# A change to a kernel

A Trainium2 kernel in raw Bass. Each change is traced through the code before it is run; then its result is given, and at the end why.

## The inputs

From the reference program:

~~~python
D_MODEL = 2048
BATCH = 1
SEQ = 256
DEPTH = 1
CHUNK = 64
N_MIXERS = 4
CONV_KERNEL = 31
LN_EPS = 1e-5
RWKV_HEAD_DIM = 64
RWKV_HEADS = D_MODEL // RWKV_HEAD_DIM
DECAY_LORA = 96
AAA_LORA = 96
GATE_LORA = 256
GN_EPS = 64e-5
SHORT_KERNEL = 3
FOX_HEAD_DIM = 128
FOX_HEADS = D_MODEL // FOX_HEAD_DIM
Q_BLOCK = 128
D_FF = 4 * D_MODEL
RMS_EPS = 1e-6
D_MIX = D_MODEL
D_POOL = D_MIX // 2
POOL_WINDOWS = (2, 4, 8, 16)
N_POOL_GROUPS = len(POOL_WINDOWS)
POOL_GROUP = D_POOL // N_POOL_GROUPS
D_ATTN = D_MIX - D_POOL
N_HEADS = 8
HEAD_DIM = D_ATTN // N_HEADS
IDX_HEADS = 16
IDX_DIM = 64
INDEXER_SCALE = (IDX_HEADS * IDX_DIM) ** -0.5
MAX_TOPK = 256
N_BUCKETS = 32
MAX_DISTANCE = 128
PEER_HEADS = 8
PEER_KEYS = 128
N_EXPERTS = PEER_KEYS * PEER_KEYS
PEER_QDIM = 256
PEER_HALF = PEER_QDIM // 2
PEER_TOPK = 16
PEER_CHUNK = 128
ALPHA = (2 * DEPTH) ** 0.25
BETA = (8 * DEPTH) ** -0.25
NEG_INF = -1e30
D_IN = sum(SPLIT_SIZES)
_drawn_inputs = setup_inputs
def setup_inputs(seed=0):
    out = dict(first_inputs(seed))
    for name, value in second_inputs(seed + 1).items():
        if name != "x":
            out[name + "_2"] = value
    return out
def setup_inputs(seed=0):
    import zlib
    import numpy as np
    out = dict(_drawn_inputs(seed))
    spreads = {}
    factors = {'norm1_g': 3.041,
     'cc_b_in': 3.117,
     'cc_ln_g': 2.944,
     'cc_ln_b': 3.298,
     'ln2_b_2': 2.79,
     'norm2_g': 3.358,
     'cc_dw_b': 3.354,
     'cc_b_out': 3.996}
    for name, (base, spread) in spreads.items():
        noise = np.random.default_rng([zlib.crc32(name.encode()), seed]).standard_normal(out[name].shape)
        drawn = base * np.exp(spread * noise) if base else spread * noise
        out[name] = __import__('jax').numpy.asarray(drawn.astype(out[name].dtype))
    for name, factor in factors.items():
        out[name] = (out[name] * factor).astype(out[name].dtype)
    return out
~~~

## The kernel

This version passes the check below. Parts that the changes do not touch are left out, as marked.

~~~python
from contextlib import ExitStack
import concourse.bass as bass
from concourse import mybir
F32 = mybir.dt.float32
F32R = mybir.dt.float32r
U32 = mybir.dt.uint32
ACT = mybir.ActivationFunctionType
ALU = mybir.AluOpType
AX = mybir.AxisListType.X
P = 128
TOK = 256
NT = TOK // P
D = 2048
KT = D // P
D_FF = 4 * D
TAPS = 31
PAD = TAPS - 1
PE_TAPS, LAST_TAPS = 2, 11
CONV_STEPS = 2 * (TAPS - PE_TAPS + 2)
LAST_STEPS = 2 * (TAPS - LAST_TAPS + 1)
LN_EPS, RMS_EPS = 1e-5, 1e-6
ALPHA = 2 ** 0.25
HEADS = 8
IDX_HEADS = 16
IDX_DIM = 64
IDX_SCALE = (IDX_HEADS * IDX_DIM) ** -0.5
TOPK = 64
NEG = -1e30
TAKEN = -3e38
WINDOWS = (2, 4, 8, 16)
BUCKETS = 32
PEER_HEADS = 8
PEER_TOPK = 16
KEYS = 128
SLOTS = PEER_HEADS * PEER_TOPK
RING = 8
DENSE = 1344
CUTS = (0, 512, 1024, DENSE)
PIECES = len(CUTS) - 1
EARLY = CUTS[2]
REST = D - DENSE
V_SLOTS = 5
V_ROWS = 6
G_IN, G_OUT, G_MLP, G_PROJ, G_MIX, G_QRY, G_END = 0, 8, 12, 44, 54, 58, 62
SUBS = 8
PARTS = 4
PART = TOK // 2 // PARTS
HALF = SLOTS // 2
SHARE = HALF // PARTS
PART_ROWS = ("s0 s1 s2 s3 r0 r1 r2 r3 " * 2
# ... lines 51 to 57 stand in the diff
TO_MEAN = -KT / SHIFT_TILES
CHUNKS = ((0, 2), (2, 4), (4, 8), (8, 12), (12, 16))
C_ID, C_ONE, C_IOTA, C_CAUSAL, C_CNT, C_HOT, C_ALPHA, C_END = 0, 128, 256, 384, 896, 1920, 2304, 2432
V_N1, V_N2, V_FIN, V_BV, V_BG, V_DWB, V_LNG, V_LNB, V_BOUT, V_L1G, V_L1B, V_PSC, V_END = (
    0, 16, 32, 48, 64, 80, 96, 112, 128, 144, 160, 176, 184)
PROJ_ORDER = (8, 9, 0, 1, 4, 5, 2, 3, 6, 7)
CHOSEN = ((0, 0, 0), (1, 0, 0), (0, 0, 1), (1, 0, 1), (0, 1), (0, 2), (0, 3), (1, 1), (1, 2), (1, 3))
SCORED = ((0, 0, 0), (1, 0, 0), (0, 0, 1), (1, 0, 1), (0, 1), (1, 1), (0, 2), (1, 2), (0, 3), (1, 3))
def build(nc, a, out):
    with ExitStack() as ctx:
        def sem(name):
            return ctx.enter_context(nc.semaphore(name))
        def at(name, offset, shape, dtype=F32):
            return nc.alloc_sbuf_tensor_at(name, [shape[0], *shape[1:]], dtype, offset=offset)
        KB = 1024
        base = (nc.sbuf_base + 63) // 64 * 64
        o_x, o_t, o_ah, o_al = base, base + 16 * KB, base + 32 * KB, base + 48 * KB
        o_raw, o_hi, o_lo = base + 64 * KB, base + 96 * KB, base + 112 * KB
        o_z = base + 128 * KB
        o_c = o_z + 64 * KB
        X = at("X", o_x, [P, KT, TOK])
        T = at("T", o_t, [P, KT, TOK])
        fold = T[:, KT - 4:KT]
        A = at("A", o_ah, [P, 2, KT, TOK], F32R)
        assert o_al == o_ah + KT * TOK * 4
        A_hi, A_lo = A[:, 0], A[:, 1]
        raw = at("raw", o_raw, [P, 4, 4, 512])
        w_hi = at("w_hi", o_hi, [P, 4, 2, 512], F32R)
        w_lo = at("w_lo", o_lo, [P, 4, 2, 512], F32R)
        cst = at("cst", o_c, [P, C_END])
        o = o_c + C_END * 4
        VT = at("VT", o, [P, V_END]); o += V_END * 4
        dwT = at("dwT", o, [P, KT, 32]); o += KT * 32 * 4
        mean_sb = at("mean_sb", o, [P, TOK]); o += TOK * 4
        root = at("root", o, [P, TOK]); o += TOK * 4
        rstd = at("rstd", o, [P, TOK]); o += TOK * 4
        rb = at("rb", o, [BUCKETS, HEADS]); o += 64
        warm = at("warm", o, [P, 8]); o += 64
        assert o <= nc.sbuf_usable_end, (o, nc.sbuf_usable_end)
        ident = cst[:, C_ID:C_ID + P]
        ones = cst[:, C_ONE:C_ONE + P]
        alpha_id = cst[:, C_ALPHA:C_ALPHA + P]
        xnat = at("xnat", o_z + 16 * KB, [P, NT, D])
        xsc = at("xsc", o_z + 32 * KB, [P, NT, D])
        dwn = at("dwn", o_z + 56 * KB, [P, D // 4])
        vecs = at("vecs", o_al + 8 * KB, [P, 2, P])
        rbB = at("rbB", o_z + 44 * KB, [BUCKETS, HEADS, P])
        xstat = at("xstat", o_al + 13 * KB, [P, NT, 8])
        brow = at("brow", o_z + 32 * KB, [P, HEADS, 384])
        Z = at("Z", o_z, [P, KT, TOK])
        B = at("B", o_z + 16 * KB, [P, 2, KT, TOK], F32R)
        B_hi, B_lo = B[:, 0], B[:, 1]
        upad = at("upad", o_z + 48 * KB, [P, 2, PAD + TOK])
        sig = at("sig", o_z + 51 * KB, [P, 2, TOK])
        diag = at("diag", o_z + 53 * KB, [P, 2, LAST_TAPS, P])
        relu = at("relu", o_z + 48 * KB, [P, 4, TOK])
        sq = at("sq", o_z + 52 * KB, [P, 4, TOK])
        tile_sum = at("tile_sum", o_z + 56 * KB, [P, TOK])
        rstd2 = at("rstd2", o_z + 57 * KB, [P, TOK])
        xsq = at("xsq", o_z + 58 * KB, [P, 4, TOK])
        proj = at("proj", o_z, [P, 40, TOK])
        wt = at("wt", o_z + 48 * KB, [P, KT, IDX_DIM + IDX_HEADS])
        twice = at("twice", o_z + 54 * KB, [IDX_DIM, 2, IDX_DIM])
        kw = at("kw", o_z + 55 * KB, [IDX_DIM + IDX_HEADS, TOK])
        BT = at("BT", o_z + 40 * KB, [P, HEADS, TOK])
        kidx = at("kidx", o_z + 58 * KB, [P, TOK])
        widx = at("widx", o_z + 59 * KB, [P, NT, IDX_HEADS])
        score = at("score", o_z + 59 * KB + 256, [P, TOK])
        work = at("work", o_z + 60 * KB + 256, [P, TOK])
        keep = at("keep", o_z + 61 * KB + 256, [P, NT, TOK])
        top8 = at("top8", o_z + 63 * KB + 256, [P, 8])
        stat = at("stat", o_z + 63 * KB + 512, [P, 2, HEADS])
        shift = at("shift", o_z + 62 * KB, [P, 2, TOK])
        mix_sum = at("mix_sum", o_z + 56 * KB, [P, TOK])
        L = (at("L0", o_z + 32 * KB, [P, HEADS, P]), at("L1", o_z + 48 * KB, [P, HEADS, TOK]))
        pT = (at("pT0", o_z + 36 * KB, [P, HEADS, P]), at("pT1", o_t, [P, 2 * HEADS, P]))
        poolw = at("poolw", o_t, [P, 4, 2, 256])
        pbuf = at("pbuf", o_t + 8 * KB, [P, 2, 2, 16 + TOK])
        vnat = at("vnat", o_t + 8 * KB, [P, NT, HEADS * P])
        qh = at("qh", o_z, [P, KT // 2, TOK])
# ... lines 138 to 174 left out
        pick = at("pick", o, [P, PARTS, P]); o += 2 * KB
# ... lines 176 to 178 left out
        member = at("member", o, [P, PARTS]); o += 64
        stack = at("stack", o, [P, PART]); o += 128
# ... lines 181 to 183 left out
        part_gate = at("part_gate", o_z + 16 * KB - 1536, [P, PARTS, PARTS, SHARE])
# ... lines 185 to 199 left out
        wmat = at("wmat", base, [P, NT * PARTS, KEYS, PART])
# ... lines 201 to 257 left out
        keyT_ps, keyT_ok, coefT_ps, coefT_ok, oh_ok, quad_ps, mat_ok = sems(
            "keyT_ps", "keyT_ok", "coefT_ps", "coefT_ok", "oh_ok", "quad_ps", "mat_ok")
# ... lines 260 to 298 left out
        def _(sp):
# ... lines 300 to 316 left out
            with sp.Fori(1, G_OUT) as g:
# ... lines 318 to 320 left out
            with sp.Fori(0, 4) as g:
                for c in range(4):
                    chunk(c, w_co, g, g + G_OUT)
            with sp.Fori(0, 4) as q:
                for part, view in enumerate((w_1, w_2)):
                    with sp.Fori(0, 4) as g:
# ... lines 327 to 332 left out
            with sp.Fori(0, 4) as g:
# ... lines 334 to 358 left out
            sp.wait_ge(row_used, RING + TOK // 2 + HALF + 3 * SHARE)
# ... lines 360 to 375 left out
        def _(pool):
            def low_weights(first, end):
                with pool.Fori(first, end) as G:
# ... lines 379 to 398 left out
            def gather(table, t, first, n):
                with pool.Fori(0, n // (2 * RING)) as r:
# ... lines 401 to 466 left out
            pool.wait_ge(mat_ok, 2 + 2 * SLOTS // 4)
# ... lines 468 to 471 left out
            for t in range(NT):
                with pool.Fori(1 if t == 0 else pairs, pairs * (t + 1)) as r:
# ... lines 474 to 477 left out
        def _(pe):
# ... lines 479 to 504 left out
            def groups(hi, lo, G0, n, ready, base=0, step=1, order=(0, 1, 2, 3), hooks={}, both=None):
                if n == 1:
                    return group(hi, lo, G0, ready, base, step, order, hooks, both)
                with pe.Fori(0, n) as g:
# ... lines 509 to 577 left out
            with pe.Fori(1, 7) as g:
# ... lines 579 to 606 left out
            with pe.Fori(1, 4) as q:
# ... lines 608 to 781 left out
                    pe.wait_ge(bank_free[2 * t + m], G_QRY + 1)
                for k in range(KT):
                    if t and k == 4:
                        first_head(0)
                    pe.wait_ge(n_out["ln1"], k + 1)
                    pe.wait_ge(raw_in[k // 4], (G_QRY + 9) * 16)
                    for m in range(2):
                        last = nc.tensor.matmul(banks[m][:, 0:P], raw[:, k // 4, k % 4, m * P:(m + 1) * P],
                                                X[:, k, t * P:(t + 1) * P], start=(k == 0), stop=(k == KT - 1))
                        if k == KT - 1:
                            last.then_inc(bank_done[2 + m] if t else fq_ps, 1)
            def head_1_queries(m):
                pe.wait_ge(fq_ok, FQ_OK + m + 1)
                for k in range(KT):
                    last = nc.tensor.matmul(bank[m][:, 0:TOK], raw[:, k // 4, k % 4, (2 + m) * P:(3 + m) * P], X[:, k, :],
                                            start=(k == 0), stop=(k == KT - 1))
                    if m == 1 and k % 2 and k < KT - 1:
                        last.then_inc(sub_used, 1)
                last.then_inc(bank_done[m], 1)
            def queries(g, hooks):
                for s in range(SUBS):
                    if s in hooks:
                        hooks[s]()
                    if g % 2 == 0:
                        pe.wait_ge(raw_in[s // 2], (G_QRY + 10) * 16)
                    elif s == 0:
                        pe.wait_ge(wq_t_in, 16 + 16 * (g // 2 + 1))
                    elif s == 4:
                        pe.wait_ge(wq_z_in, 64 + 32 * (g // 2 + 1))
                    for m in range(4):
                        if s == 0:
                            pe.wait_ge(bank_free[m], G_QRY + g + 1)
                        for k in range(2):
                            kt = 2 * s + k
                            last = nc.tensor.matmul(bank[m][:, 0:TOK],
                                                    query_weight(g, kt)[:, m * P:(m + 1) * P],
                                                    X[:, kt, :], start=(kt == 0), stop=(kt == KT - 1))
                        if s == SUBS - 1:
                            last.then_inc(bank_done[m], 1)
            subkeys_turned()
            head_0_queries(0)
            head_0_queries(1)
            first_head(1)
            head_1_queries(0)
            pe.wait_ge(key_ok, SCORED.index((1, 0, 0)) + 1)
            tokens_turned(0)
            head_1_queries(1)
            second_head()
            queries(1, {})
            for g in range(2, 4):
                queries(g, {2: key_scores(g - 1)})
            key_scores(3)()
            tokens_turned(4)
            pe.sem_inc(quad_ps, 2)
            pe.sem_inc(piece_used, 2 * PIECES)
            def turn_keys(t):
                pe.wait_ge(eid_ok, CHOSEN.index((t, 3)) + 1)
                for k in range(2):
                    last = nc.tensor.transpose(misc[t][:, k * P:(k + 1) * P], eijs[:, t, k, :], ident)
                last.then_inc(keyT_ps, 1)
            acc = ((bank[0], bank[1], misc[0]), (bank[2], bank[3], misc[1]))
            def turn_weights():
                pe.wait_ge(coef_ok, 1)
                pe.wait_ge(pe_dot_ok, PE_DOT_OK + 2)
                nc.tensor.transpose(misc[2][:, 0:P], coef[:, 0, :], ident).then_inc(coefT_ps, 1)
            def alpha_tokens(t):
                for c in range(PIECES):
                    last = nc.tensor.matmul(acc[t][c][:, 0:CUTS[c + 1] - CUTS[c]], alpha_id,
                                            hnat[:, t, CUTS[c]:CUTS[c + 1]], start=True, stop=False)
                last.then_inc(alpha_ps, 1)
            def part_tokens(q):
                for c in range(4):
                    pe.wait_ge(hn_ok, 9 + max(4 * q + c - 1, 0))
                    nc.tensor.matmul((bank[2], misc[1])[c % 2][:], pick[:, q, :], hnat[:, 1, 512 * c:512 * c + 512],
                                     start=True, stop=True).then_inc(hn_ps, 1)
            def to_parts(src, at_col, n):
                pe.wait_ge(half_ok, n)
                for q in range(PARTS):
                    last = nc.tensor.matmul(bank[3][:, at_col + q * HALF:at_col + (q + 1) * HALF], pick[:, q, :], src,
                                            start=True, stop=True)
# ... lines 862 to 868 stand in the diff
                with pe.Fori(first, first + rounds) as r:
                    for h in range(2):
                        q = 2 * r + h
                        if 2 * first < EARLY_STEPS:
                            pe.wait_ge(oh_ok, 13 * q + 13)
                        else:
                            pe.wait_ge(oh_ok, 5 * q + (8 * EARLY_STEPS + 5))
                        pe.wait_ge(mat_ok, q + 1)
                        for i in range(4):
                            last = nc.tensor.matmul(misc[2 + h][:, i * P:(i + 1) * P], hot[:, h, 1, i, :],
                                                    hot[:, h, 0, i, :], start=True, stop=True)
                        last.then_inc(quad_ps, 1)
            def row_turned(n):
                r, j = PE_ROWS[n]
                pe.wait_ge(row_in[j], 16 * r + 16)
                for c in range(4):
                    if n:
                        pe.wait_ge(turned_ok, TURNED_OK + 4 * (n - 1) + c + 1)
                    for i in range(4):
                        d = slice((4 * c + i) * P, (4 * c + i + 1) * P)
                        last = nc.tensor.transpose(turn_banks[c][:, i * P:(i + 1) * P], row(0, j)[:, d], ident)
                    last.then_inc(turned_ps, 1)
            def row_dots(n):
                if n >= 4:
                    r, j = PE_ROWS[n - 4]
                    pe.wait_ge(row_used, RING + (r + 1) * RING + j + 1)
                for k in range(KT):
                    if k % 4 == 0:
                        pe.wait_ge(turned_ok, TURNED_OK + 4 * n + k // 4 + 1)
                    last = nc.tensor.matmul(pe_dot(n), rowT[:, n % 2, k * P:(k + 1) * P], X[:, k, 0:P],
                                            start=(k == 0), stop=(k == KT - 1))
                last.then_inc(pe_dot_ps, 1)
            for m in range(4):
                pe.wait_ge(bank_free[m], G_END + 1)
            pe.wait_ge(hn_ok, 8)
            for n, (r, j) in enumerate(PE_ROWS):
                row_turned(n)
                row_dots(n)
            pe.wait_ge(turned_ok, TURNED_OK + 4 * len(PE_ROWS))
            turn_keys(0)
            pe.wait_ge(row_used, RING + (SLOTS // RING - 1) * RING)
            part_tokens(0)
            pe.wait_ge(key_neg_ok, 1)
            alpha_tokens(0)
            turn_weights()
            quads(0, 8)
            to_parts(eid_half[:], 0, 1)
            quads(8, 8)
            to_parts(gate[:, 1, HALF:SLOTS], 256, 2)
            pe.wait_ge(hn_ok, 13)
            turn_keys(1)
            pe.wait_ge(keyT_ok, 1)
            part_tokens(1)
            for q in range(2):
                part_weights(q)
                part_tokens(2 + q)
                if q:
                    pe.wait_ge(half_ok, 3)
                    pe.wait_ge(hn_ok, 9 + 4 * PARTS)
                    alpha_tokens(1)
                quads(16 + 4 * q, 4)
            part_weights(2)
            pe.wait_ge(coefT_ok, PARTS)
            quads(24, 1)
            part_weights(3)
            pe.wait_ge(coefT_ok, 1 + PARTS)
            quads(25, 7)
            pe.wait_ge(mat_ok, 2 + 2 * SLOTS // 4)
            nc.tensor.transpose(misc[3][:, 0:P], coefT[:, 1, :], ident).then_inc(coefT_ps, 1)
            def products(i, c, t, stop=False):
                cols = slice(CUTS[c], CUTS[c + 1])
                vh, vl = v_hi[i % 2][:, cols], v_lo[:, i % V_SLOTS, cols]
                dst = acc[t][c][:, 0:CUTS[c + 1] - CUTS[c]]
                gh, gl = g_hi[:, i % 2, t, :], g_lo[:, i % 2, t, :]
                nc.tensor.matmul(dst, gh, vh, start=False, stop=False)
                nc.tensor.matmul(dst, gh, vl, start=False, stop=False)
                return nc.tensor.matmul(dst, gl, vh, start=False, stop=stop)
            for i in range(KEYS):
                pe.wait_ge(glo_ok, i + 1)
                pe.wait_ge(vlo_ok, i + 1)
# ... lines 949 to 958 left out
        def _(act):
# ... lines 960 to 1069 left out
            with act.Fori(1, 7) as g:
# ... lines 1071 to 1129 left out
            def mlp_out(q):
                with act.Fori(0, 4) as g:
# ... lines 1132 to 1137 left out
            with act.Fori(1, 3) as q:
# ... lines 1139 to 1217 left out
            with act.Fori(G_MIX, G_QRY - 1) as G:
# ... lines 1219 to 1284 left out
            def hot_quad(t, r, h):
                q, first = 2 * r + (h + 32 * t), 8 * r + 4 * h
                act.wait_ge(quad_ps, q + 1)
                act.sem_inc(passed, 1)
                for k in range(2):
                    for i in range(4):
                        nc.scalar.activation(hot[:, h, k, i, :], cst[:, C_IOTA:C_IOTA + KEYS], ACT.Abs,
                                             bias=neg_key[:, k, bass.ds(first + i, 1)]).then_inc(oh_ok, 1)
                act.wait_ge(oh_ok, 13 * q + 8)
                act.sem_inc(passed, 1)
                nc.scalar.activation(hot[:, h], hot[:, h], ACT.Relu, bias=cst[:, C_IOTA + 1:C_IOTA + 2], scale=-2.0
                                     ).then_inc(oh_ok, 1)
                act.wait_ge(oh_ok, 13 * q + 9)
                act.sem_inc(passed, 1)
                for i in range(4):
                    nc.scalar.activation(hot[:, h, 0, i, :], hot[:, h, 0, i, :], ACT.Copy,
                                         scale=coefT[:, t, bass.ds(first + i, 1)]).then_inc(oh_ok, 1)
            def weights_out(t, q, r, h):
                act.wait_ge(quad_ps, 2 * r + (h + 8 * q + 32 * t + 3))
                act.sem_inc(passed, 1)
                nc.scalar.copy(wmat[:, t * PARTS + q, :, bass.ds(8 * r + 4 * h, 4)].rearrange("p i n -> p n i"),
                               misc[2 + h][:].rearrange("p (n i) -> p n i", n=4)).then_inc(mat_ok, 1)
            def part_quads(t, q, more):
                with act.Fori(0, 4 if more else 3) as r:
                    for h in range(2):
                        weights_out(t, q, r, h)
                        hot_quad(t, r + (4 * q + 1), h)
                if not more:
                    for h in range(2):
                        weights_out(t, q, 3, h)
            def weigh(t, first, end):
                act.wait_ge(row_used, RING + SLOTS * t + end)
                nc.scalar.activation(gelu[:, t, first:end], dots[:, t, first:end], ACT.Gelu).then_inc(gelu_ok, 1)
            def part_gelu(q):
                weigh(1, HALF + q * SHARE, HALF + (q + 1) * SHARE)
            def part_coefT(q):
                act.wait_ge(coefT_ps, 2 + q)
                nc.scalar.copy(coefT[:, 1, q * PART:(q + 1) * PART], misc[2][:, 0:PART]).then_inc(coefT_ok, 1)
            def part_tokens_out(q):
                for c in range(4):
                    act.wait_ge(hn_ps, 8 + 4 * q + c + 1)
                    nc.scalar.copy(hpart[q % 2][:, 512 * c:512 * c + 512], (bank[2], misc[1])[c % 2][:]).then_inc(hn_ok, 1)
            def keys_out(t):
                act.wait_ge(keyT_ps, t + 1)
                nc.scalar.mul(neg_key[:], misc[t][:, 0:2 * P].rearrange("p (s n) -> p s n", s=2), -1.0).then_inc(key_neg_ok, 1)
                if t:
                    nc.scalar.copy(keyT[:], misc[t][:, 0:2 * P].rearrange("p (s n) -> p s n", s=2)).then_inc(keyT_ok, 1)
                act.wait_ge(key_neg_ok, t + 1)
            def soft(t):
                act.wait_ge(gcen_ok, t + 1)
                nc.scalar.activation(gate[:, t, :], gate[:, t, :], ACT.Exp).then_inc(gexp_ok, 1)
            def value_high(i, cols):
                if cols.start == 0:
                    act.wait_ge(v_in[i % V_SLOTS], 16 * (i // V_SLOTS) + 32)
                    act.wait_ge(piece_used, PIECES * i + 2)
                nc.scalar.copy(v_hi[i % 2][:, cols], v_raw[:, i % V_SLOTS, cols]).then_inc(vhi_ok, 1)
            def weights_high(i):
                act.wait_ge(piece_used, PIECES * i + 3)
                nc.scalar.copy(g_hi[:, i % 2].rearrange("p t (q n) -> p (t q) n", q=PARTS), wmat[:, :, i, :]).then_inc(ghi_ok, 1)
            def row_turned_out(n):
                if n >= 2:
                    act.wait_ge(pe_dot_ps, PE_DOT_PS + n - 1)
                for c in range(4):
                    act.wait_ge(turned_ps, TURNED_PS + 4 * n + c + 1)
                    nc.scalar.copy(rowT[:, n % 2, 512 * c:512 * c + 512], turn_banks[c][:]).then_inc(turned_ok, 1)
            for n, (r, j) in enumerate(PE_ROWS):
                if (r, j) == (SOFT_AT, 3):
                    act.wait_ge(eid_ok, CHOSEN.index((0, 3)) + 1)
                    nc.scalar.copy(pick[:].rearrange("p q (b n) -> p q b n", b=PARTS),
                                   ident.rearrange("p (q n) -> p q n", q=PARTS)
                                   .unsqueeze(2).broadcast_to([P, PARTS, PARTS, PART])).then_inc(hn_ok, 1)
                    soft(0)
                    load_table(ACT.Gelu, 6)
                row_turned_out(n)
            keys_out(0)
            part_tokens_out(0)
            act.wait_ge(pe_dot_ok, PE_DOT_OK + 2)
            weigh(0, 0, SLOTS)
            act.wait_ge(coefT_ps, 1)
            nc.scalar.copy(coefT[:, 0, :], misc[2][:, 0:P]).then_inc(coefT_ok, 1)
            act.sem_inc(mat_ok, 2)
            act.wait_ge(coefT_ok, 1)
            for h in range(2):
                hot_quad(0, 0, h)
            for q in range(3):
                part_quads(0, q, True)
            soft(1)
            load_table(ACT.Gelu, 4)
            part_quads(0, 3, False)
            keys_out(1)
            weigh(1, 0, HALF)
            act.wait_ge(eid_ok, len(CHOSEN))
            part_tokens_out(1)
            for q in range(2):
                part_gelu(q)
                part_coefT(q)
                part_tokens_out(2 + q)
                act.wait_ge(coefT_ok, 2 + q)
                for h in range(2):
# ... lines 1384 to 1394 stand in the diff
            part_coefT(3)
            for q in range(2, 4):
                with act.Fori(1 if q == 2 else 0, 4) as r:
                    for h in range(2):
                        weights_out(1, q, r, h)
            act.wait_ge(mat_ok, 2 + 2 * SLOTS // 4)
            weights_high(0)
            for i in range(1, 4):
                value_high(i, early)
                weights_high(i)
                value_high(i, late)
            act.wait_ge(coefT_ps, 2 + PARTS)
            nc.scalar.copy(coef[:, 1, :], misc[3][:, 0:P]).then_inc(coefT_ok, 1)
            for i in range(4, KEYS):
                value_high(i, early)
                weights_high(i)
                value_high(i, late)
            load_table(ACT.Sqrt, 5)
            for t in range(NT):
                act.wait_ge(var_ok, t + 1)
                nc.scalar.activation(fstat[:, t, 3:4], fstat[:, t, 2:3], ACT.Sqrt).then_inc(rt_ok, 1)
        @block.vector
        def _(dve):
            step = Steps(dve, dve_step)
            V = nc.vector
            def over_tiles(tile, n):
                return tile.unsqueeze(1).broadcast_to([P, n, tile.shape[1]])
            def normalise(n, src, sums, pair, scaled, low):
                def less_rest(c):
                    first, end = CHUNKS[c]
                    tiles = src[:, first:end, :]
                    step(V.tensor_tensor(tiles, tiles, over_tiles(pair[:, 0, :], end - first), ALU.add))
                dve.wait_ge(n_meansb[n], 3)
                less_rest(0)
                dve.wait_ge(n_var[n], 1)
                V.scalar_tensor_tensor(rstd[:], sums[:, 0:TOK], LN_EPS, pair[:, 1, :], ALU.add, ALU.subtract
                                       ).then_inc(n_eps[n], 1)
                less_rest(1)
                dve.wait_ge(n_root[n], 1)
                step(V.reciprocal(rstd[:], root[:]))
                scaled(0)
                scaled(1)
                for c in range(2, len(CHUNKS)):
                    less_rest(c)
                    low(c - 2)
                    scaled(c)
                for c in range(len(CHUNKS) - 2, len(CHUNKS)):
                    low(c)
            def reciprocal_root(n, ps, eps, done):
                dve.wait_ge(done, 1)
                V.tensor_scalar(rstd[:], ps[:, 0:TOK], eps, None, ALU.add).then_inc(n_eps[n], 1)
                dve.wait_ge(n_root[n], 1)
                step(V.reciprocal(rstd[:], root[:]))
            def low_part(n, c, src, hi, lo):
                first, end = CHUNKS[c]
                dve.wait_ge(n_hi[n], c + 1)
                V.tensor_tensor(lo[:, first:end, :], src[:, first:end, :], hi[:, first:end, :].bitcast(F32), ALU.subtract
                                ).then_inc(n_op[n], (end - first) // 2)
            def rms_tiles(n, g, gain, base):
                for m in range(4):
                    k = 4 * g + m
                    V.tensor_scalar(T[:, k, :], X[:, k, :], VT[:, gain + k:gain + k + 1], None, ALU.mult
                                    ).then_inc(n_out[n], 1)
                for m in range(4):
                    k = 4 * g + m
                    dve.wait_ge(n_hi[n], k + 1)
                    V.tensor_tensor(A_lo[:, k, :], T[:, k, :], A_hi[:, k, :].bitcast(F32), ALU.subtract
                                    ).then_inc(n_op[n], 1)
                    dve.wait_ge(n_sq[n], k + 1)
                    if k == 0:
                        V.tensor_copy(tile_sum[:], xsq[:, m, :]).then_inc(ssq_ok, 1)
                    else:
                        dve.wait_ge(ssq_ok, base + k)
                        V.tensor_tensor(tile_sum[:], tile_sum[:], xsq[:, m, :], ALU.add).then_inc(ssq_ok, 1)
            dve.sem_inc(rsq_ok, 4)
            dve.sem_inc(row_used, RING)
            V.memset(warm[:], 1.0).then_inc(warm_xeps_ok, 1)
            step(V.memset(upad[:, :, 0:PAD], 0.0), hold=False)
            for c in range(4):
                dve.wait_ge(part_in[c], 16)
# ... lines 1475 to 1539 left out
            with dve.Fori(0, 6) as g:
# ... lines 1541 to 1843 left out
            def part_dots(q, first, n):
                dve.wait_ge(hn_ok, 9 + 4 * (q + 1))
                for i in range(q * SHARE + first, q * SHARE + first + n):
                    N = SLOTS + HALF + i
                    dve.wait_ge(row_in[i % RING], 16 * (N // RING) + 16)
                    V.tensor_tensor_reduce(out=part_row[PART_ROWS[i]], in0=part_row[PART_ROWS[i]], in1=hpart[q % 2][:],
                                           scale=1.0, scalar=0.0, op0=ALU.mult, op1=ALU.add,
                                           accum_out=dots[:, 1, HALF + i:HALF + i + 1]).then_inc(row_used, 1)
            def membership():
                step(V.tensor_reduce(member[:], ident.rearrange("p (b n) -> p b n", b=PARTS), AX, ALU.add), hold=False)
                step(V.tensor_reduce(stack[:], ident.rearrange("p (b n) -> p n b", b=PARTS), AX, ALU.add), hold=False)
# ... lines 1855 to 1861 left out
            def of_members(col):
                return V.tensor_tensor(part_gate[:], bank[3][:, col:col + 256].rearrange("p (q b s) -> p q b s", q=PARTS, b=PARTS),
                                       member[:].unsqueeze(1).unsqueeze(3).broadcast_to([P, PARTS, PARTS, SHARE]), ALU.mult)
            def experts_in_parts():
                dve.wait_ge(half_ps, 1)
                step(of_members(0))
                step(V.tensor_reduce(eid_half[:].rearrange("p (q s) -> p q s", q=PARTS),
                                     part_gate[:].rearrange("p q b s -> p q s b"), AX, ALU.add))
                V.tensor_copy(part_eid[:], eid_half[:]).then_inc(eid_ok, 1)
            def gates_in_parts():
                dve.wait_ge(half_ps, 2)
                step(of_members(256))
                dve.sem_inc(half_ok, 1)
            def one_hots(r):
                for h in range(2):
                    q = 2 * r + (h + 32)
                    dve.wait_ge(quad_ps, q + 1)
                    V.tensor_tensor(hot[:, h, 1], iota.unsqueeze(1).broadcast_to([P, 4, KEYS]),
                                    keyT[:, 1, bass.ds(8 * r + 4 * h, 4)].unsqueeze(2)
                                    .broadcast_to([P, 4, KEYS]), ALU.is_equal).then_inc(oh_ok, 1)
                    for i in range(4):
                        V.tensor_scalar(hot[:, h, 0, i, :], iota,
                                        keyT[:, 0, bass.ds(8 * r + (4 * h + i), 1)],
                                        coefT[:, 1, bass.ds(8 * r + (4 * h + i), 1)],
                                        ALU.is_equal, ALU.mult).then_inc(oh_ok, 1)
            def coefficients(t, n):
                dve.wait_ge(gelu_ok, t + 1)
                V.tensor_tensor(coef[:, t, 0:n], gelu[:, t, 0:n], gate[:, t, 0:n], ALU.mult).then_inc(coef_ok, 1)
            def part_coefficients(q):
                dve.wait_ge(gelu_ok, 3 + q)
                dve.wait_ge(coefT_ps, 1 + q)
                mine = slice(HALF + q * SHARE, HALF + (q + 1) * SHARE)
                V.tensor_tensor(part_coef[:, HALF:SLOTS].rearrange("p (b s) -> p b s", b=PARTS), part_gate[:, q],
                                gelu[:, 1, mine].unsqueeze(1).broadcast_to([P, PARTS, SHARE]), ALU.mult).then_inc(coef_ok, 1)
            def value_low(i):
                dve.wait_ge(vhi_ok, 2 * i + 2)
                V.tensor_tensor(v_lo[:, i % V_SLOTS], v_raw[:, i % V_SLOTS], v_hi[i % 2][:].bitcast(F32),
                                ALU.subtract).then_inc(vlo_ok, 1)
            def weights_low(i):
                dve.wait_ge(ghi_ok, i + 1)
                V.tensor_tensor(g_lo[:, i % 2].rearrange("p t (q n) -> p (t q) n", q=PARTS), wmat[:, :, i, :],
                                g_hi[:, i % 2].bitcast(F32).rearrange("p t (q n) -> p (t q) n", q=PARTS),
                                ALU.subtract).then_inc(glo_ok, 1)
            def gathered(n):
                j, N, t = n % RING, NT * rounds + n // RING, n // SLOTS
                dve.wait_ge(row_in[j], 16 * N + 16)
                dve.wait_ge(row_used, N * RING + (RING + j))
                V.scalar_tensor_tensor(rest[:, t, :], vrow[j], coef[:, t, n % SLOTS:n % SLOTS + 1],
                                       rest[:, t, :], ALU.mult, ALU.add).then_inc(row_used, 1)
            choose(0, 0, 0)
            choose(1, 0, 0)
            choose(0, 0, 1)
            dve.wait_ge(hn_ok, 4)
            expert_dots(0, 0, 1)
            choose(1, 0, 1)
            expert_dots(0, 1, 1)
            choose(0, 1)
            expert_dots(0, 2, 2)
            choose_within(0, 2, 0, 4)
            expert_dots(0, 5, 3)
            choose_within(0, 3, 0, 8)
            dve.sem_inc(gcen_ok, 1)
            expert_dots(0, 9, 1)
            choose_within(1, 1, 0, 10)
            expert_dots(0, 11, 1)
            choose_within(1, 2, 0, 12)
            gates(0)
            expert_dots(0, 13, 3)
            dve.wait_ge(hn_ok, 8)
            expert_dots(1, 0, 1, 0, 1)
            coefficients(0, SLOTS)
            expert_dots(1, 0, 1, 1)
            expert_dots(1, 1, 1)
            choose_within(1, 3, 1, 2)
            expert_dots(1, 3, 1)
            dve.sem_inc(gcen_ok, 1)
            experts_to_parts()
            membership()
            expert_dots(1, 4, 1)
            experts_in_parts()
            expert_dots(1, 5, 3)
            gates(1)
            dve.sem_inc(half_ok, 1)
            part_dots(0, 0, SHARE)
            coefficients(1, HALF)
            part_dots(1, 0, 2)
            gates_in_parts()
            part_coefficients(0)
            part_dots(1, 2, SHARE - 2)
# ... lines 1951 to 1969 stand in the diff
            for i in range(KEYS):
                if i == KEYS // NT:
                    dve.wait_ge(coefT_ok, 2 + PARTS)
                weights_low(i)
                gathered(2 * i)
                if i:
                    value_low(i)
                gathered(2 * i + 1)
            def norm_stats(t):
                f = fstat[:, t, :]
                for c in range(2):
                    cols = slice(c * REST % 512, REST if c else REST % 512)
                    step(V.bn_stats(bn[:, t, PIECES + c, :], rest[:, t, cols]), hold=False)
                for c in range(PIECES):
                    dve.wait_ge(mixed_ok, PIECES * t + c + 1)
                    step(V.bn_stats(bn[:, t, c, :], acc[t][c][:, 0:CUTS[c + 1] - CUTS[c]]), hold=c == PIECES - 1)
                step(V.bn_aggr(f[:, 0:2], bn[:, t]))
                V.tensor_scalar(f[:, 2:3], f[:, 1:2], LN_EPS, None, ALU.add).then_inc(var_ok, 1)
            acc = ((bank[0], bank[1], misc[0]), (bank[2], bank[3], misc[1]))
            def norm_out(t, half):
                f = fstat[:, t, :]
                if half == 0:
                    dve.wait_ge(rt_ok, t + 1)
                    step(V.reciprocal(f[:, 4:5], f[:, 3:4]))
                for c in range(2 * half, 2 * half + 2):
                    cols = slice(CUTS[c], CUTS[c + 1]) if c < PIECES else slice(DENSE, D)
                    src = acc[t][c][:, 0:cols.stop - cols.start] if c < PIECES else rest[:, t, :]
                    step(V.scalar_tensor_tensor(y[:, t, cols], src, f[:, 0:1], gb[0][:, cols], ALU.subtract, ALU.mult),
                         hold=c % 2)
                cols = slice(half * D // 2, (half + 1) * D // 2)
                V.scalar_tensor_tensor(y[:, t, cols], y[:, t, cols], f[:, 4:5], gb[1][:, cols],
                                       ALU.mult, ALU.add).then_inc(y_ok, 1)
            dve.wait_ge(row_used, (NT + 2) * (SLOTS // RING) * RING + RING)
            norm_stats(0)
            norm_stats(1)
            dve.wait_ge(gb_in, 32)
            for t in range(NT):
                for half in range(2):
                    norm_out(t, half)
def shape_table():
    import numpy as np
    t = np.zeros((P, C_END), np.float32)
    p, s = np.arange(P)[:, None], np.arange(TOK)[None, :]
    t[:, C_ID:C_ID + P] = np.eye(P)
    t[:, C_ONE:C_ONE + P] = 1.0 / D
    for b in range(NT):
        t[:, C_CAUSAL + b * TOK:C_CAUSAL + (b + 1) * TOK] = np.where(s <= p + b * P, 0.0, NEG)
    for g, w in enumerate(WINDOWS):
        t[:, C_CNT + g * TOK:C_CNT + (g + 1) * TOK] = 1.0 / np.minimum(s + 1, w)
    dist = np.maximum(TOK - 1 - np.arange(384), 0)
    exact = BUCKETS // 2
    far = exact + (np.log(np.maximum(dist, 1) / exact) / np.log(128 / exact) * (BUCKETS - exact)).astype(np.int32)
    bucket = np.where(dist < exact, dist, np.minimum(far, BUCKETS - 1))
    t[0:BUCKETS, C_HOT:C_HOT + 384] = bucket[None, :] == np.arange(BUCKETS)[:, None]
    t[:, C_IOTA:C_IOTA + KEYS] = np.arange(KEYS)
    t[:, C_ALPHA:C_ALPHA + P] = ALPHA * np.eye(P)
    return t
_INS = {"x": "x", "norm1_g": "norm1_g", "norm2_g": "norm2_g", "mlp_w1": "mlp_w1", "mlp_w2": "mlp_w2",
        "cc_w_in": "cc_w_in", "cc_b_in": "cc_b_in", "cc_dw": "cc_dw", "cc_dw_b": "cc_dw_b", "cc_ln_g": "cc_ln_g",
        "cc_ln_b": "cc_ln_b", "cc_w_out": "cc_w_out", "cc_b_out": "cc_b_out", "final_g": "final_g",
        "w_in_2": "w_in_2", "pool_w_2": "pool_w", "pool_scale_2": "pool_scale", "rel_bias_2": "rel_bias",
        "w_out_2": "w_out_2", "ln1_g_2": "ln1_g", "ln1_b_2": "ln1_b", "peer_wq_2": "peer_wq",
        "peer_subkeys_2": "peer_subkeys", "peer_u_2": "peer_u", "peer_v_2": "peer_v", "ln2_g_2": "ln2_g",
        "ln2_b_2": "ln2_b"}
def kernel(**inputs):
    import numpy as _np
    import concourse.bacc as _bacc
    from concourse import mybir as _mybir
    from concourse.bass_utils import run_bass_kernel_spmd as _run
    nc = _bacc.Bacc("TRN2", target_bir_lowering=False, num_devices=1)
    arrays, args = {}, {}
    for name, short in _INS.items():
        arr = _np.ascontiguousarray(inputs[name])
        arrays[f"in_{name}"] = arr
        args[short] = nc.dram_tensor(f"in_{name}", arr.shape, _mybir.dt.from_np(arr.dtype), kind="ExternalInput").ap()
    table = shape_table()
    arrays["in_table"] = table
    args["table"] = nc.dram_tensor("in_table", table.shape, F32, kind="ExternalInput").ap()
    out = nc.dram_tensor("out_0", (1, TOK, D), F32, kind="ExternalOutput").ap()
    build(nc, args, out)
    r = _run(nc, [arrays], core_ids=[0])
    return r.results[0]["out_0"]
~~~

## The check

Each version is built for the chip and then run in the instruction-level simulator with its race detector on. The run must end, and the outputs must be finite and agree with the reference within bounds. A version can fail by a data race, a semaphore race, a deadlock, NaN or inf, wrong values, a read of memory that it has not written, or a refusal by the build. The simulator fills memory that was never written with NaN and refuses most reads of bytes that still belong to an earlier tile.

## Change 1, to the kernel above

~~~diff
--- before.py
+++ after.py
@@ -51,7 +51,7 @@
              + "s0 s1 s2 s3 x1 x2 r2 r3 " * 2
              + "s0 s1 s2 s3 x1 x2 x3 s0 s1 s2 s3 x1 x2 x3 x4 s0 "
              + "s1 s2 s3 x1 x2 x3 x4 s0 s1 s2 s3 x1 x3 x4 s0 s1").split()
-EARLY_STEPS = TOK // 2 // 4 + 2 * PART // 4
+EARLY_STEPS = TOK // 2 // 4 + 2 * PART // 4 + 2
 SOFT_AT = 10
 PE_ROWS = [(r, j) for r in range(4, SLOTS // RING - 1) for j in (3, 7) if (r, j) != (4, 3)]
 SHIFT_TILES = 12
@@ -862,7 +862,7 @@
                 last.then_inc(half_ps, 1)
             def part_weights(q):
                 pe.wait_ge(coef_ok, 3 + q)
-                pe.wait_ge(mat_ok, 2 + min(TOK // 2 // 4 + q * PART // 4, EARLY_STEPS + 1))
+                pe.wait_ge(mat_ok, 2 + min(TOK // 2 // 4 + q * PART // 4, EARLY_STEPS - 1))
                 nc.tensor.matmul(misc[2][:, 0:PART], coef[:, 1, :], ident[:, q * PART:(q + 1) * PART], start=True, stop=False)
                 nc.tensor.matmul(misc[2][:, 0:PART], part_coef[:], stack[:], start=False, stop=True).then_inc(coefT_ps, 1)
             def quads(first, rounds):
@@ -1384,11 +1384,14 @@
                     hot_quad(1, 4 * q, h)
                 part_quads(1, q, False)
             part_gelu(2)
+            part_coefT(2)
+            act.wait_ge(coefT_ok, PARTS)
+            for h in range(2):
+                hot_quad(1, 8, h)
             early, late = slice(0, EARLY), slice(EARLY, DENSE)
             act.wait_ge(row_used, RING + last_use("x2") + 1)
             value_high(0, early)
             value_high(0, late)
-            part_coefT(2)
             part_gelu(3)
             for h in range(2):
                 weights_out(1, 2, 0, h)
@@ -1951,19 +1954,19 @@
             part_dots(2, 0, 7)
             part_coefficients(1)
             part_dots(2, 7, SHARE - 7)
-            part_dots(3, 0, SHARE - 2)
+            part_dots(3, 0, 9)
             part_coefficients(2)
-            value_low(0)
-            part_dots(3, SHARE - 2, 2)
+            part_dots(3, 9, SHARE - 9)
             dve.wait_ge(keyT_ok, 1)
-            dve.wait_ge(coefT_ok, PARTS)
+            dve.wait_ge(oh_ok, 13 * EARLY_STEPS)
             with dve.Fori(EARLY_STEPS // 2 - 16, EARLY_STEPS // 2 - 15) as r:
                 one_hots(r)
             part_coefficients(3)
-            with dve.Fori(EARLY_STEPS // 2 - 15, EARLY_STEPS // 2 - 12) as r:
+            value_low(0)
+            with dve.Fori(EARLY_STEPS // 2 - 15, 12) as r:
                 one_hots(r)
             dve.wait_ge(coefT_ok, 1 + PARTS)
-            with dve.Fori(EARLY_STEPS // 2 - 12, 16) as r:
+            with dve.Fori(12, 16) as r:
                 one_hots(r)
             dve.wait_ge(rest_ok, 1)
             dve.wait_ge(coef_ok, 2 + PARTS)
~~~

### Trace

1. The hunks, in order.
 - `EARLY_STEPS` gains 2: TOK//2//4 = 32, plus 2*32//4 = 16, plus 2 gives 50 (it was 48). It feeds the `oh_ok` thresholds and the DVE loop bounds.
 - `part_weights`: the cap in the `mat_ok` wait goes from EARLY_STEPS + 1 to EARLY_STEPS - 1. It guards PSUM `misc[2]`.
 - ACT: `part_coefT(2)` moves ahead of `value_high(0)`, with a `coefT_ok` wait and `hot_quad(1, 8, h)` for h = 0, 1. These touch `hot`, `neg_key`, `coefT`, `oh_ok`.
 - DVE: the `part_dots(3)` split moves from 14+2 to 9+7, and `value_low(0)` moves behind `part_coefficients(3)`. The wait on `coefT_ok` becomes one on `oh_ok` at 650, and the `one_hots` ranges change.

2. Does each step have exactly one producer? ACT `hot_quad(t, r, h)` is step 2r + h + 32t. The last printed early one was step 47; `hot_quad(1, 8, h)` adds 48 and 49. DVE `one_hots(r)` gives 2r + h + 32. The first loop is Fori(9, 10), steps 50 and 51. The second is Fori(10, 12), steps 52 to 55. The third is Fori(12, 16), steps 56 to 63. So 0 to 63 are covered once each.

3. Do the PE thresholds match? ACT posts 8 + 1 + 4 = 13 per step, DVE 1 + 4 = 5. `quads(24, 1)` tests 48 < 50, true: q = 48 waits for 637, q = 49 for 650. ACT's totals after those steps are 49*13 = 637 and 650. `quads(25, 7)` tests 50 < 50, false: q = 50 waits for 250 + 405 = 655, which is 650 + 5. q = 51 waits for 660, q = 63 for 720, and 650 + 14*5 = 720. All agree.

4. Can DVE increments meet an ACT or PE wait meant for ACT's increments? ACT waits at 13q + 8 and 13q + 9, so 632, 633, 645 and 646. DVE first increments after `dve.wait_ge(oh_ok, 13 * EARLY_STEPS)` = 650, a value that only ACT's last copy of step 49 reaches. The two sources do not mix. The same wait orders DVE's writes of `hot` behind ACT's.

5. The removed `dve.wait_ge(coefT_ok, PARTS)` protected reads of `coefT[:, 1, 64:96]`. Step 50 reads columns 72 to 75. Who orders that? `part_coefT(2)` raises `coefT_ok` to 4 (1 for token half 0, then 2, 3, 4). ACT then passes `act.wait_ge(coefT_ok, PARTS)` before the hot quads whose last increment makes 650. The order is carried through completion semaphores. The second loop reads columns up to 8*11 + 7 = 95, still part 2. The third starts at column 96, after `dve.wait_ge(coefT_ok, 1 + PARTS)`. Had the old expression `EARLY_STEPS // 2 - 12` stayed it would be 13, but both bounds are now the literal 12.

6. ACT's own new reads: step 48 uses `coefT` and `neg_key` columns 64 to 67, step 49 columns 68 to 71. `coefT` is covered by the wait just named. `neg_key` for t = 1 was written by `keys_out(1)`, which ends in `act.wait_ge(key_neg_ok, t + 1)`. Inside `hot_quad`, the in-place Relu and Copy have their `oh_ok` waits. Abs, Relu and Copy are the functions the preceding quads already run after the `ACT.Gelu` load; the Trainium skill's "ScalarE: Activation LUTs" says cheap functions stand in every set. Where `neg_key` lies is left out, so an overlay by a DMA cannot be checked.

7. Is `hot` free? Step 48 waits for `quad_ps` >= 49, step 49 for 50. PE starts the semaphore at 2, so these mean steps 46 and 47 have finished their matmuls. DVE step 50 waits for 51, meaning PE finished step 48; step 51 waits for 52. Each half is released by the step two before.

8. The PSUM bank `misc[2]`. `part_weights(2)` waits for 2 + min(48, 49) = 50, so outputs 0 to 47 are copied, the same number as before. `part_weights(3)` waits for 2 + min(56, 49) = 51, also unchanged: output 48, the last user of `misc[2]`, is copied. Step 49 uses `misc[3]`. Step 48's write to `misc[2]` stands behind `pe.wait_ge(coefT_ok, PARTS)`, after ACT read part 2's transpose. Step 50's write stands behind `1 + PARTS`, after ACT read part 3's. The bank rule on the PSUM page (no two engines on one bank at once) is kept by these waits.

9. Does the new order close a cycle? The chain is walked in turn.
 - ACT finishes `part_quads(1, 1, False)` (outputs up to 47, `mat_ok` = 50), then `part_gelu(2)` waits for `row_used` through `part_dots(2)`; `gelu_ok` becomes 5.
 - DVE runs `part_dots(3, 0, 9)`, needing `hn_ok` 25 from `part_tokens_out(3)`, which ACT issued before `part_gelu(2)`. Then `part_coefficients(2)` needs `gelu_ok` 5 and `coefT_ps` 3, giving `coef_ok` 5.
 - PE `part_weights(2)` gives `coefT_ps` 4; ACT `part_coefT(2)` gives `coefT_ok` 4, then steps 48 and 49 bring `oh_ok` to 650.
 - PE runs `quads(24, 1)`: `mat_ok` 49 and 50 are met, and `quad_ps` reaches 52.
 - ACT `value_high(0)` waits for the last use of x2, index 52 of `PART_ROWS`, inside the nine dots 48 to 56. `vhi_ok` becomes 2.
 - DVE does dots 57 to 63, releasing `part_gelu(3)`, passes 650, and writes steps 50 and 51.

10. Onward: `part_gelu(3)` gives `gelu_ok` 6, and `weights_out(1, 2, 0, h)` waits for `quad_ps` 51 and 52, both reached, making `mat_ok` 52. DVE `part_coefficients(3)` needs `gelu_ok` 6 and `coefT_ps` 4 and gives `coef_ok` 6. PE `part_weights(3)` runs; ACT `part_coefT(3)` makes `coefT_ok` 5; PE enters step 50 needing `mat_ok` 51. DVE's `value_low(0)` needs only `vhi_ok` 2. Step 52 waits for `quad_ps` 53, that is step 50, now free to run. A middle trip, step 56, needs step 54 and `coefT_ok` 5. The last, 63, needs step 61 and ends with `mat_ok` 66. No cycle appears.

11. Could moving `value_low(0)` hurt? It writes `v_lo[:, 0]` later than before, after every `part_dots`, so an overlay with row buffers is only safer. It reads `v_hi[0]`, which is next overwritten by `value_high(2)` behind `piece_used` 8. That needs products of i = 0, which wait for `vlo_ok` 1. The in-order DVE still issues value 0 before value 1. Waits of the left-out SP and Pool lines on `vlo_ok` would see a delay, not another count.

12. `part_coef` is rewritten by `part_coefficients(3)` after `coefT_ps` 4, so PE has read part 2's copy. The 9+7 split still totals SHARE = 16 with indices 48 to 63 once each. Row arrival waits are computed from i, not from the split.

13. Weighing: counts, banks and order close on the printed lines. The riskiest new access is DVE's read of `coefT` columns 72 onward without its own `coefT_ok` wait, closed by `dve.wait_ge(oh_ok, 13 * EARLY_STEPS)` behind `act.wait_ge(coefT_ok, PARTS)`. The residual risk is a left-out user of `EARLY_STEPS` or an overlay of `neg_key`. The forecast is that the version passes.

Verdict before the run: it passes the check (chance of passing: 88 in 100).

### Result

The version passed the check.

## Why change 1 passed

A near version failed with a semaphore race:

~~~text
SemaphoreRace: DVE (I-19675) increments semaphore 237:oh_ok from 650 to 651 and is not ordered after Activation (I-14975)'s wait for it >= 645, which can be met by Activation (I-14966) (incremented it to 638), Activation (I-14967) (incremented it to 639), Activation (I-14968) (incremented it to 640), Activation (I-14969) (incremented it to 641), Activation (I-14970) (incremented it to 642), Activation (I-14971) (incremented it to 643), Activation (I-14972) (incremented it to 644), Activation (I-14973) (incremented it to 645) and also by Activation (I-14966) (incremented it to 638), Activation (I-14967) (incremented it to 639), Activation (I-14968) (incremented it to 640), Activation (I-14969 [cut]
~~~

From that version to this one:

~~~diff
--- before.py
+++ after.py
@@ -1959,5 +1959,5 @@
             part_dots(3, 9, SHARE - 9)
             dve.wait_ge(keyT_ok, 1)
-            dve.wait_ge(coefT_ok, PARTS)
+            dve.wait_ge(oh_ok, 13 * EARLY_STEPS)
             with dve.Fori(EARLY_STEPS // 2 - 16, EARLY_STEPS // 2 - 15) as r:
                 one_hots(r)
~~~

The weak place is the handover of `oh_ok` from ACT to DVE. The new `hot_quad(1, 8, h)` makes steps 48 and 49 ACT's. In step 49 ACT waits for 13*49 + 8 = 645 and then for 646, and its last copy makes 650. DVE then builds step 50 and raises the same semaphore. The line that keeps this right is `dve.wait_ge(oh_ok, 13 * EARLY_STEPS)`, 13*50 = 650.

The near version had `dve.wait_ge(coefT_ok, PARTS)` there. That value, 4, is posted by `part_coefT(2)` before either new quad. The next DVE wait, `quad_ps` at 51, shows only that PE finished step 48, which needed `oh_ok` 637. Neither orders DVE after ACT's waits in step 49, or after the increments that those waits count. The message says this: DVE's increment from 650 to 651 "is not ordered after" ACT's wait for 645. The rule is the checker's: for a `wait_ge` on increments of 1, as here, an increment that the wait did not count must be ordered after that wait, or after the increments that the wait counted.

The dropped `coefT_ok` wait is not missed. ACT passes its own `act.wait_ge(coefT_ok, PARTS)` before the quads that lead to 650, so DVE's read of `coefT` from column 72 is ordered too. Before the change ACT's last early step was 47.

On a chip. No chip run of this version is shown, and a pass in the simulator leaves that open.

The trace in hindsight. The forecast was right. Step 4 decided it: it names 645 and 646, and the 650 that keeps DVE's increments away from them. Step 5 correctly shows why the dropped `coefT_ok` wait is covered. Step 13 ranks the `coefT` read as riskiest, while the near run broke on the semaphore of step 4; the same line closes both. Step 6 left the place of `neg_key` open, and step 11's "only safer" for `v_lo` is a guess, since the layout of `hot` and `part_coef` is not printed. The pass settles both for the simulator only.

To carry over. When steps of a shared counting semaphore move from one engine to another, check that the second engine's first increment is ordered after each wait that the first engine's increments are to meet, or after the increments which that wait counts, and not merely after the data it reads. A wait for the first engine's final count is one way.
